# A change to a kernel

A Trainium2 kernel in Tile for eight cores. Each change is traced through the code before it is run; then its result is given, and at the end why.

## The inputs

From the reference program:

~~~python
D_MODEL = 2048
BATCH = 1
SEQ = 256
DEPTH = 1
GRID_W = 64
MEM_LEN = 256
EPS = 1e-6
NA_HEADS = 8
NA_HEAD_DIM = 128
NA_WIDTH = NA_HEADS * NA_HEAD_DIM
NA_ROWS_MAX = 8
NA_COLS = 16
MLA_HEADS = 8
MLA_Q_RANK = 512
MLA_KV_RANK = 256
MLA_NOPE_DIM = 128
MLA_ROPE_DIM = 64
MLA_V_DIM = 128
MLA_QK_DIM = MLA_NOPE_DIM + MLA_ROPE_DIM
MLA_WIDTH = MLA_HEADS * MLA_V_DIM
ROPE_THETA = 10000.0
Q_BLOCK = 128
D_MIX = NA_WIDTH + MLA_WIDTH
IN_WIDTH = 3 * NA_WIDTH + MLA_Q_RANK + MLA_KV_RANK + MLA_ROPE_DIM
X_HEADS = 4
X_HEAD_DIM = D_MODEL // X_HEADS
D_FF = ((8 * D_MODEL + 3 * 256 - 1) // (3 * 256)) * 256
kernel_name = "hybrid_natten_mla_encoder"
_drawn_inputs = setup_float32
def setup_float32(seed: int = 0) -> dict:
    key = jax.random.key(0)
    ks = jax.random.split(key, 24)
    def dense(k, shape, fan_in):
        return jax.random.normal(k, shape, jnp.float32) * (fan_in ** -0.5)
    def gain(k, shape):
        return 1.0 + 0.02 * jax.random.normal(k, shape, jnp.float32)
    L = DEPTH
    return {
        "x": jax.random.normal(ks[0], (BATCH, SEQ, D_MODEL), jnp.float32),
        "mem": jax.random.normal(ks[1], (BATCH, MEM_LEN, D_MODEL), jnp.float32),
        "ln_mix": gain(ks[2], (L, D_MODEL)),
        "w_in": dense(ks[3], (L, D_MODEL, IN_WIDTH), D_MODEL),
        "q_norm": gain(ks[4], (L, MLA_Q_RANK)),
        "kv_norm": gain(ks[5], (L, MLA_KV_RANK)),
        "w_uq": dense(ks[6], (L, MLA_Q_RANK, MLA_HEADS * MLA_QK_DIM), MLA_Q_RANK),
        "w_ukv": dense(ks[7], (L, MLA_KV_RANK, MLA_HEADS * (MLA_NOPE_DIM + MLA_V_DIM)), MLA_KV_RANK),
        "na_rpb": 0.1 * jax.random.normal(ks[8], (L, NA_HEADS, 2 * NA_ROWS_MAX - 1, 2 * NA_COLS - 1), jnp.float32),
        "na_out_norm": gain(ks[9], (L, NA_WIDTH)),
        "mla_out_norm": gain(ks[10], (L, MLA_WIDTH)),
        "w_out": dense(ks[11], (L, D_MIX, D_MODEL), D_MIX),
        "ln_mem": gain(ks[12], (L, D_MODEL)),
        "mem_norm": gain(ks[13], (L, D_MODEL)),
        "w_xq": dense(ks[14], (L, D_MODEL, D_MODEL), D_MODEL),
        "w_xk": dense(ks[15], (L, D_MODEL, D_MODEL), D_MODEL),
        "w_xv": dense(ks[16], (L, D_MODEL, D_MODEL), D_MODEL),
        "w_xo": dense(ks[17], (L, D_MODEL, D_MODEL), D_MODEL),
        "ln_ffn": gain(ks[18], (L, D_MODEL)),
        "w_gate": dense(ks[19], (L, D_MODEL, D_FF), D_MODEL),
        "w_up": dense(ks[20], (L, D_MODEL, D_FF), D_MODEL),
        "w_down": dense(ks[21], (L, D_FF, D_MODEL), D_FF),
        "final_norm": gain(ks[22], (D_MODEL,)),
    }
def setup_float32(seed=0):
    import zlib
    import numpy as np
    out = dict(_drawn_inputs(seed))
    spreads = {}
    factors = {'q_norm': 5.442,
     'kv_norm': 3.457,
     'na_out_norm': 5.333,
     'mla_out_norm': 5.487,
     'ln_mem': 8.0,
     'mem_norm': 8.0,
     'ln_ffn': 5.115,
     'final_norm': 2.828}
    for name, (base, spread) in spreads.items():
        noise = np.random.default_rng([zlib.crc32(name.encode()), seed]).standard_normal(out[name].shape)
        drawn = base * np.exp(spread * noise) if base else spread * noise
        out[name] = __import__('jax').numpy.asarray(drawn.astype(out[name].dtype))
    for name, factor in factors.items():
        out[name] = (out[name] * factor).astype(out[name].dtype)
    return out
def setup_inputs():
    return {k: jnp.asarray(v).astype(jnp.bfloat16) for k, v in setup_float32(0).items()}
~~~

## The kernel

This version passes the check below. Parts that the changes do not touch are left out, as marked.

~~~python
import numpy as np
from concourse import mybir, bass
F16 = mybir.dt.float16
F32 = mybir.dt.float32
BF = mybir.dt.bfloat16
AF = mybir.ActivationFunctionType
OP = mybir.AluOpType
AX = mybir.AxisListType
ALL = ("core_a", "core_b", "hbm")
EPS = 1e-6
def input_shard_spec():
    col = (None, None, ALL)
    return {
        "w_uq": col, "w_ukv": col, "w_out": col,
        "w_xq": col, "w_xk": col, "w_xv": col, "w_xo": col,
        "w_gate": col, "w_up": col, "w_down": (None, ALL, None),
        "na_rpb": (None, ALL, None, None),
        "na_out_norm": (None, ALL), "mla_out_norm": (None, ALL),
        "ln_mem": (None, ALL), "ln_ffn": (None, ALL),
    }
def _tables():
    i = np.arange(128)
# ... lines 23 to 25 left out
    rope = np.concatenate([np.tile(cos, (4, 1)), np.tile(np.concatenate([sin, -sin], 0), (2, 1))], 1)
# ... lines 27 to 31 left out
    R, p = i // 16, i % 16
# ... lines 33 to 36 left out
    J = np.zeros((128, 128), np.float16)
# ... lines 38 to 51 left out
def _pack(d):
    off, o = {}, 0
    for k, v in d.items():
        off[k] = (o, v.shape[1])
        o += v.shape[1]
    return np.concatenate(list(d.values()), 1), off
def kernel(tc, ins, outs):
    nc = tc.nc
    V, A, T, S, Q = nc.vector, nc.scalar, nc.tensor, nc.sync, nc.gpsimd
    rope_np, s8_np, d16 = _tables()
    b16, o16 = _pack(d16)
    t_rope = nc.inline_tensor(rope_np, name="tabrope")
# ... lines 64 to 66 left out
    G = [list(range(8))]
    W = {k: v[0] for k, v in ins.items() if k != "final_norm"}
    out = outs[0][0]
    SYNC = mybir.DependencyInfo(mybir.DependencyClass.Sync, mybir.DependencyReason.DATA)
    DEPTH = 4
    ET = mybir.EngineType
    ENG = {ET.PE, ET.Activation, ET.DVE, ET.Pool, ET.SP}
    with tc.sbuf_pool(name="perm", bufs=1) as PP, tc.psum_pool(name="ps", bufs=8) as PSP:
        def psum():
            return PSP.tile([128, 512], F32, name="psb", tag="psb")
        cur = [PP]
        def sb(shape, dt, name, tag=None):
            return cur[0].tile(shape, dt, name=name, tag=tag or name)
        c_all = sb([128, 8, 2, 256], F16, "c_all")
# ... lines 81 to 92 left out
        v_all = sb([128, 8, 2, 256], F16, "v_all")
        shared = [c_all, ssc, *y_all[0], *y_all[1], *ssy[0], *ssy[1], *u1_all, *ss1, *s_all, *ss2, *x2r, v_all]
        NS = 40
        with tc.collective(replica_groups=G, shared_outs=[t[:] for t in shared], sems=NS) as cc, tc.manual_schedule(engines=ENG):
            sems = list(cc.sems)
            def xch(dst, src, kind, pat):
                sem = sems.pop(0)
                inc = cc.remote_dma_broadcast_einops(dst, src, remote_sem=sem, **{kind: pat})
                cc.wait_inc(sem, inc, acquire=[dst])
            stream = []
            def wload(dst, src):
                d = S.dma_start(out=dst, in_=src)
                if len(stream) >= DEPTH:
                    tc.add_manual_dep(d.ins, stream[-DEPTH].ins.name, SYNC, reason="bounded DMA queue")
                stream.append(d)
            def rows(ap):
                return ap.rearrange("(k p) c -> p k c", p=128)
            def wload_k(tile, src, step):
                v = rows(src)
                n = v.shape[1]
                for k in range(0, n, step):
                    wload(tile[:, k:k + step, :], v[:, k:k + step, :])
# ... lines 115 to 119 left out
            def D(n):
                o, w = o16[n]
                return k16[:, o:o + w]
            w_out = sb([128, 16, 256], BF, "w_out")
            w_xq = sb([128, 16, 256], BF, "w_xq")
# ... lines 125 to 131 left out
            kxT = sb([128, 2, 256], F16, "kxT")
            def rsqrt(dst, src, scale=1.0):
                n = dst.shape[0]
                A.activation(dst, src, AF.Ln, bias=epst[0:n, :], scale=scale)
                A.activation(dst, dst, AF.Exp, scale=-0.5)
            def rstd_bcast(parts, sel, name):
                ps = psum()
                n = 0
                for ssd in parts:
                    w = ssd.shape[1]
                    T.matmul(ps[:, n:n + w], k8[:, sel, :], ssd, start=True, stop=True)
                    n += w
                r = sb([128, n], F32, name)
                rsqrt(r[:], ps[:, 0:n])
                return r
            def softmax_a(ps, name, scale=None):
                nm = sb([128, 1], F32, name + "nm")
                p = sb([128, 256], F16, name + "p")
                rs = sb([128, 1], F32, name + "rs")
                V.reduce_max(nm[:], ps[:, 0:256], axis=AX.X, negate=True)
                if scale is None:
                    A.activation(p[:], ps[:, 0:256], AF.Exp, bias=nm[:], accum_out=rs[:])
                else:
                    V.tensor_tensor(nm[:], nm[:], scale, op=OP.mult)
                    A.activation(p[:], ps[:, 0:256], AF.Exp, bias=nm[:], scale=scale, accum_out=rs[:])
                V.reciprocal(rs[:], rs[:])
                dg = sb([128, 128], F16, name + "dg")
                V.tensor_scalar(dg[:], id16[:], rs[:], None, op0=OP.mult)
                return p, dg, name
            def softmax_b(h):
                p, dg, name = h
                pt = psum()
                pT = sb([128, 2, 128], F16, name + "pT")
                for kt in range(2):
                    T.matmul(pt[:, kt * 128:(kt + 1) * 128], p[:, kt * 128:(kt + 1) * 128], dg[:], start=True, stop=True)
                V.tensor_copy(pT[:].rearrange("p a b -> p (a b)"), pt[:, 0:256])
                return pT
            def ssq_a(src, name):
                t = sb(list(src.shape), BF, "sq" + name)
                A.activation(t[:], src, AF.Square)
                return t
            def ssq_b(t, name, dst):
                shp = list(t.shape)
                ps = psum()
                w = shp[-1]
                if len(shp) == 3:
                    for c in range(shp[1]):
                        T.matmul(ps[0:1, 0:w], onesb[:], t[:, c, :], start=(c == 0), stop=(c == shp[1] - 1))
                else:
                    T.matmul(ps[0:1, 0:w], onesb[:], t[:], start=True, stop=True)
                r = sb([1, w], F32, "ssr" + name)
                cp = V.tensor_copy(r[:], ps[0:1, 0:w])
                xch(dst[:], r[:], "repeat", "R p t -> S (R p) t")
                return cp
            with tc.sbuf_pool(name="early", bufs=1) as EP, tc.sbuf_pool(name="early2", bufs=1) as EQ:
                cur[0] = EP
                w_c = EP.tile([128, 16, 128], BF, name="w_c")
                w_qkv = EP.tile([128, 3, 16, 128], BF, name="w_qkv")
                w_uq = EP.tile([128, 4, 192], BF, name="w_uq")
                w_ukv = EP.tile([128, 2, 256], BF, name="w_ukv")
                rope_t = EP.tile([128, 2, 256], F32, name="rope_t")
                brev = EP.tile([128, 2, 256], BF, name="brev")
                x_sb = EP.tile([128, 2, 2048], BF, name="x_sb", tag="xin")
                jk = u1_all[0][:].rearrange("p a b c -> p (a b c)").bitcast(BF)[:, 0:1024]
                grow = EP.tile([16, 128], BF, name="grow")
                grow2 = EP.tile([32, 128], BF, name="grow2")
                jk2 = u1_all[1][:].rearrange("p a b c -> p (a b c)").bitcast(BF)[:, 0:1024]
                w_xv = EQ.tile([128, 16, 256], BF, name="w_xv")
                warm = w_xv[:].rearrange("p a b -> p (a b)")
                ones32 = EP.tile([128, 128], F32, name="ones32")
                A.dma_start(out=id16[:], in_=t_id[:, :])
                for q in range(2):
                    for h in range(2):
                        wload(x_sb[:, q, h * 1024:(h + 1) * 1024], W["x"][q * 128:(q + 1) * 128, h * 1024:(h + 1) * 1024])
                        if q + h == 0:
                            S.dma_start(out=grow[:], in_=W["ln_mix"].rearrange("(k p) -> k p", p=128))
# ... lines 208 to 213 left out
                def warm_pe(n):
                    ps = psum()
                    for _ in range(n):
                        T.matmul(ps[:], warm[:, 0:128], warm[:, 0:512], start=True, stop=True)
                warm_pe(6)
                r0 = 0
# ... lines 220 to 225 left out
                    r0 += v.shape[0]
                spid = S.partition_id()
                coff = 3072 + (spid - spid // 7) * 128 - (spid // 6) * 64
                coff = nc.s_assert_within(coff, 3072, 3776, skip_runtime_bounds_check_because="pid is in range(8)")
                wload_k(w_c, W["w_in"][:, bass.ds(coff, 128)], 4)
                S.dma_start(out=k8[:].rearrange("p a b -> p (a b)"), in_=t_s8[:, :])
                wload_k(w_qkv[:, 0], W["w_in"][:, bass.ds(spid * 128, 128)], 4)
                wload(w_uq[:], rows(W["w_uq"]))
                wload(w_ukv[:], rows(W["w_ukv"]))
                def gains(src, n, dst):
                    ps = psum()
                    T.matmul(ps[:, 0:n], src[:], id16[0:n, 0:n], start=True, stop=True)
                    V.tensor_copy(dst, ps[:, 0:n])
                def transp(src, q, goff, dst, acts, mid=None):
                    for kg in range(4):
                        ps = psum()
                        for k in range(4):
                            T.matmul(ps[:, k * 128:(k + 1) * 128], src[:, q, (kg * 4 + k) * 128:(kg * 4 + k + 1) * 128], id16[:], start=True, stop=True)
                        nv = 4 - acts[kg]
                        if nv:
                            V.tensor_tensor(dst[:, kg * 4:kg * 4 + nv, q * 128:(q + 1) * 128], ps[:, 0:nv * 128].rearrange("p (a b) -> p a b", a=nv),
                                            g32[:, goff + kg * 4:goff + kg * 4 + nv].unsqueeze(2).broadcast_to([128, nv, 128]), op=OP.mult)
                        if mid is not None:
                            mid(kg)
                        for k in range(nv, 4):
                            kk = kg * 4 + k
                            A.activation(dst[:, kk, q * 128:(q + 1) * 128], ps[:, k * 128:(k + 1) * 128], AF.Copy, scale=g32[:, goff + kk:goff + kk + 1])
                class Stats:
                    def __init__(self, src, name):
                        self.src, self.name = src, name
                        self.s4 = sb([128, 2, 2], F32, "s4" + name)
                        self.s2 = sb([128, 2], F32, "s2" + name)
                    def half(self, q, h, dve=False):
                        v = self.src[:, q, h * 1024:(h + 1) * 1024]
                        if dve:
                            V.scalar_tensor_tensor(jk2, v, 1.0, v, op0=OP.mult, op1=OP.mult, accum_out=self.s4[:, q, h:h + 1])
                        else:
                            A.activation(jk, v, AF.Square, accum_out=self.s4[:, q, h:h + 1])
                    def sums(self):
                        V.tensor_tensor(self.s2[:], self.s4[:, :, 0], self.s4[:, :, 1], op=OP.add)
                        self.ds = EP.tile([128, 2, 128], F32, name="ds" + self.name, tag="ds")
                        for q in range(2):
                            V.tensor_scalar(self.ds[:, q, :], id32[:], self.s2[:, q:q + 1], None, op0=OP.mult)
                    def finish(self):
                        ps = psum()
                        T.matmul(ps[:, 0:256], ones32[:], self.ds[:].rearrange("p a b -> p (a b)"), start=True, stop=True)
                        self.row = EP.tile([128, 256], F32, name="Rr" + self.name)
                        rsqrt(self.row[:], ps[:, 0:256], 1.0 / 2048)
                        rsqrt(self.s2[:], self.s2[:], 1.0 / 2048)
                gains(grow, 16, g32[:, 0:16])
                xT = EQ.tile([128, 16, 256], F16, name="xT", tag="xT")
                stx = Stats(x_sb, "x")
                for q in range(2):
                    transp(x_sb, q, 0, xT, (0, 0, 0, 0) if q == 0 else (0, 0, 0, 4), lambda kg, q=q: stx.half(q, kg // 2) if kg % 2 == 0 else None)
                    if q == 0:
                        V.tensor_copy(id32[:], id16[:])
                gains(grow2, 32, g32[:, 16:48])
                stx.sums()
                gc = sb([128, 1], F32, "gc")
                vpid = V.partition_id()
# ... lines 286 to 289 left out
                for k in range(16):
                    T.matmul(psc[:, 0:256], w_c[:, k, :], xT[:, k, :], start=(k == 0), stop=(k == 15))
                    if k == 11:
                        stx.finish()
                c32 = sb([128, 256], F32, "c32")
                V.tensor_tensor(c32[:], psc[:, 0:256], stx.row[:], op=OP.mult)
                c_snd = sb([128, 2, 256], F16, "c_snd")
                A.activation(c_snd[:, 0, :], c32[:], AF.Copy, scale=gc[:])
                V.scalar_tensor_tensor(c_snd[:, 1, :], c32[:], gc[:], c_snd[:, 0, :], op0=OP.mult, op1=OP.subtract)
                sqc = ssq_a(c32[:], "c")
                xch(c_all[:], c_snd[:], "repeat", "R p h t -> S p R h t")
                mem_sb = EP.tile([128, 2, 2048], BF, name="mem_sb", tag="xin")
                for q in range(2):
                    for h in range(2):
                        wload(mem_sb[:, q, h * 1024:(h + 1) * 1024], W["mem"][q * 128:(q + 1) * 128, h * 1024:(h + 1) * 1024])
                qT = sb([128, 256], F16, "qT")
                kT = sb([128, 256], F16, "kT")
                vn = sb([128, 2, 128], F16, "vn")
                ps = psum()
                for k in range(8):
                    T.matmul(ps[:, 0:256], w_qkv[:, 0, k, :], xT[:, k, :], start=(k == 0), stop=False)
                ssr = ssq_b(sqc, "c", ssc)
                for k in range(8, 16):
                    T.matmul(ps[:, 0:256], w_qkv[:, 0, k, :], xT[:, k, :], start=False, stop=(k == 15))
                V.scalar_tensor_tensor(qT[:], ps[:, 0:256], 128 ** -0.5, stx.row[:], op0=OP.mult, op1=OP.mult)
                wload(rope_t[:].rearrange("p a b -> p (a b)"), t_rope[:, :])
                tc.add_manual_dep(stream[-1].ins, ssr.ins.name, SYNC, reason="send first")
                for j in (1, 2):
                    wload_k(w_qkv[:, j], W["w_in"][:, bass.ds(spid * 128 + j * 1024, 128)], 4)
                    if j == 1:
                        S.dma_start(out=k16[:], in_=t16[:, :])
                        for r in range(4):
                            S.dma_start(
                                out=brev[(r % 2) * 64:(r % 2) * 64 + 64, r // 2, :].rearrange("p (a b) -> p a b", a=4),
                                in_=bass.AP(ins["na_rpb"], 31 * (7 - r) - 48, [[1, 64], [31, 4], [1, 64]]))
                xo = EP.tile([128, 2, 256], BF, name="xo")
                wload(xo[:], rows(W["x"][:, bass.ds(spid * 256, 256)]))
                wload_k(w_out, W["w_out"], 4)
                w_xk = EQ.tile([128, 16, 256], BF, name="w_xk")
                wload_k(w_xk, W["w_xk"], 4)
                wload_k(w_xv, W["w_xv"], 4)
                wload_k(w_xq, W["w_xq"], 4)
                wload_k(w_xo, W["w_xo"], 4)
                for h, n in ((0, "w_gate"), (1, "w_up")):
                    wload_k(wga[:, h], W[n][:, 0:256], 4)
                memT = EQ.tile([128, 16, 256], F16, name="memT")
                stm = Stats(mem_sb, "m")
                for q in range(2):
                    transp(mem_sb, q, 16, memT, (0, 0, 2, 4))
                for q in range(2):
                    stm.half(q, 0)
                    stm.half(q, 1, True)
                stm.sums()
                def attn_out(q, m, pT, vt, g):
                    ps = psum()
                    for kt in range(2):
                        T.matmul(ps[:, 0:128], vt[:, kt, :], pT[:, kt, :], start=(kt == 0), stop=(kt == 1))
                    y = sb([128, 128], F16, f"y{q}{m}")
                    V.tensor_scalar(y[:], ps[:, 0:128], g, None, op0=OP.mult)
                    xch(y_all[q][m][:], y[:], "repeat", "R p t -> S p R t")
                    return ssq_a(ps[:, 0:128], f"y{q}{m}")
                cos, sin = rope_t[:, 0, :], rope_t[:, 1, :]
                def rope(E, src, name):
                    t = sb([128, 256], F32, name + "t")
                    u = sb([128, 256], F32, name + "u")
                    E.tensor_tensor(t[64:128, :], src[64:128, 0:256], cos[64:128, :], op=OP.mult)
                    E.tensor_tensor(u[64:96, :], src[96:128, 0:256], sin[96:128, :], op=OP.mult)
                    E.tensor_tensor(u[96:128, :], src[64:96, 0:256], sin[64:96, :], op=OP.mult)
                    E.tensor_tensor(t[64:128, :], t[64:128, :], u[64:128, :], op=OP.add)
                    return t
                kr32 = sb([128, 256], F32, "kr32")
                Q.tensor_tensor(kr32[64:128, :], c_all[64:128, 6, 0, :], c_all[64:128, 6, 1, :], op=OP.add)
                krot = rope(Q, kr32, "kr")
                kr = sb([128, 2, 256], F16, "kr")
                Q.tensor_copy(kr[64:128, 0, :], krot[64:128, :])
                Q.tensor_tensor(kr[64:128, 1, :], krot[64:128, :], kr[64:128, 0, :], op=OP.subtract)
                msk = sb([128, 2, 256], BF, "msk")
                for q in range(2):
                    Q.tensor_tensor(msk[:, q, :], brev[:, q, :], D("mask"), op=OP.add)
                def proj_T(w, k0, nk, c0, cn, p0=0):
                    ps = psum()
                    n = 0
                    for k in range(nk):
                        for h in range(2):
                            T.matmul(ps[p0:p0 + cn, 0:256], w[:, k, c0:c0 + cn], c_all[:, k0 + k, h, :], start=(n == 0), stop=(n == 2 * nk - 1))
                            n += 1
                    return ps
                psr = proj_T(w_uq, 0, 4, 128, 64, 64)
                Rkv = rstd_bcast([ssc[:]], 1, "Rkv")
                ps = psum()
                for kt in range(2):
                    T.matmul(ps[:, 2 * kt:2 * kt + 2], ssc[:, kt * 128:(kt + 1) * 128], k8[:, 0:2, 0], start=True, stop=True)
                RC = sb([128, 2, 2], F32, "RC")
                rsqrt(RC[:].rearrange("p a b -> p (a b)"), ps[:, 0:4])
                psk = proj_T(w_ukv, 4, 2, 0, 128)
                psq = proj_T(w_uq, 0, 4, 0, 128)
                stm.finish()
                qrot = rope(V, psr, "qr")
                kn = sb([128, 2, 256], F16, "kn")
                kn32 = sb([128, 256], F32, "kn32", tag="c32")
                qr = sb([128, 2, 256], F16, "qr")
                qn = sb([128, 2, 256], F16, "qn")
                V.tensor_tensor(kn32[:], psk[:, 0:256], Rkv[:], op=OP.mult)
                V.tensor_scalar(RC[:, :, 0], RC[:, :, 0], 192 ** -0.5, None, op0=OP.mult)
                A.activation(qr[64:128, 0, :], qrot[64:128, :], AF.Copy)
                A.activation(kn[:, 0, :], kn32[:], AF.Copy)
                A.activation(qn[:, 0, :], psq[:, 0:256], AF.Copy)
                V.tensor_tensor(qr[64:128, 1, :], qrot[64:128, :], qr[64:128, 0, :], op=OP.subtract)
                V.tensor_tensor(kn[:, 1, :], kn32[:], kn[:, 0, :], op=OP.subtract)
                V.tensor_tensor(qn[:, 1, :], psq[:, 0:256], qn[:, 0, :], op=OP.subtract)
                ps = psum()
                vm = sb([128, 2, 128], F16, "vm")
                for kt in range(2):
                    n = 0
                    for k in range(2):
                        for h in range(2):
                            T.matmul(ps[:, kt * 128:(kt + 1) * 128], c_all[:, 4 + k, h, kt * 128:(kt + 1) * 128], w_ukv[:, k, 128:256], start=(n == 0), stop=(n == 3))
                            n += 1
                    A.activation(vm[:, kt, :], ps[:, kt * 128:(kt + 1) * 128], AF.Copy, scale=RC[:, kt, 1:2])
                psm = []
                for q in range(2):
                    ps = psum()
                    qs = slice(q * 128, (q + 1) * 128)
                    hi = slice(64, 128)
                    mm = [(qn[:, 0, qs], kn[:, 0, :]), (qn[:, 0, qs], kn[:, 1, :]), (qn[:, 1, qs], kn[:, 0, :]),
                          (qr[hi, 0, qs], kr[hi, 0, :]), (qr[hi, 1, qs], kr[hi, 0, :]), (qr[hi, 0, qs], kr[hi, 1, :])]
                    for n, (l, r) in enumerate(mm):
                        T.matmul(ps[:, 0:256], l, r, start=(n == 0), stop=(n == len(mm) - 1))
                    psm.append(ps)
                hml = [softmax_a(psm[q], f"ml{q}", RC[:, q, 0:1]) for q in range(2)]
                ps = psum()
                for k in range(16):
                    T.matmul(ps[:, 0:256], w_qkv[:, 1, k, :], xT[:, k, :], start=(k == 0), stop=(k == 15))
                V.tensor_tensor(kT[:], ps[:, 0:256], stx.row[:], op=OP.mult)
                pTm = [softmax_b(hml[q]) for q in range(2)]
                sqml = [attn_out(q, 1, pTm[q], vm, gmla) for q in range(2)]
                psn = []
                for q in range(2):
                    ps = psum()
                    T.matmul(ps[:, 0:256], qT[:, q * 128:(q + 1) * 128], kT[:], start=True, stop=False)
                    T.matmul(ps[:, 0:256], D("J"), msk[:, q, :], start=False, stop=True)
                    psn.append(ps)
                hna = [softmax_a(psn[q], f"na{q}") for q in range(2)]
# ... lines 433 to 435 left out
                for q in range(2):
                    for k in range(16):
                        T.matmul(ps[:, q * 128:(q + 1) * 128], xT[:, k, q * 128:(q + 1) * 128], w_qkv[:, 2, k, :], start=(k == 0), stop=(k == 15))
                    A.activation(vn[:, q, :], ps[:, q * 128:(q + 1) * 128], AF.Copy, scale=stx.s2[:, q:q + 1])
                pT = [softmax_b(hna[q]) for q in range(2)]
                sqna = [attn_out(q, 0, pT[q], vn, gna) for q in range(2)]
                V.tensor_copy(sel32[:, 0, :], D("selh"))
                V.tensor_copy(sel32[:, 1, :], D("selsum"))
                for q in range(2):
                    ssq_b(sqna[q], f"y{q}0", ssy[q][0])
                pst = psum()
                for ct in range(2):
                    for q in range(2):
                        T.matmul(pst[:, ct * 256 + q * 128:ct * 256 + (q + 1) * 128], xo[:, q, ct * 128:(ct + 1) * 128], id16[:], start=True, stop=True)
                V.tensor_copy(xTo[:].rearrange("p a b -> p (a b)"), pst[:])
                cur[0] = PP
                def bc(r):
                    return r.unsqueeze(1).broadcast_to([128, 2, 128])
                def v2(ap):
                    return ap.rearrange("p (a b) -> p a b", a=2)
                x1 = [sb([128, 2, 128], F32, f"x1{q}") for q in range(2)]
                x2 = [sb([128, 2, 128], F32, f"x2{q}") for q in range(2)]
                def send_norm(xt, goff, dst, q, nm):
                    u = sb([128, 2, 128], F16, f"u{nm}{q}")
                    V.tensor_tensor(u[:], xt[:], g32[:, goff:goff + 2].unsqueeze(2).broadcast_to([128, 2, 128]), op=OP.mult)
                    xch(dst[:], u[:], "repeat", "R p c t -> S p R c t")
                    return ssq_a(xt[:], f"{nm}{q}")
                def out_mm(q, m):
                    ps = psum()
                    for ct in range(2):
                        for r in range(8):
                            T.matmul(ps[:, ct * 128:(ct + 1) * 128], w_out[:, m * 8 + r, ct * 128:(ct + 1) * 128],
                                     y_all[q][m][:, r, :], start=(r == 0), stop=(r == 7))
                    return ps
                def xk(dt):
                    ps = psum()
                    for k in range(16):
                        T.matmul(ps[:, 0:256], w_xk[:, k, dt * 128:(dt + 1) * 128], memT[:, k, :], start=(k == 0), stop=(k == 15))
                    V.scalar_tensor_tensor(kxT[:, dt, :], ps[:, 0:256], 512 ** -0.5, stm.row[:], op0=OP.mult, op1=OP.mult)
                vx = sb([128, 2, 256], F16, "vx")
                def xv(kt):
                    ps = psum()
                    for k in range(16):
                        T.matmul(ps[:, 0:256], memT[:, k, kt * 128:(kt + 1) * 128], w_xv[:, k, :], start=(k == 0), stop=(k == 15))
                    A.activation(vx[:, kt, :], ps[:, 0:256], AF.Copy, scale=stm.s2[:, kt:kt + 1])
                t1 = []
                for q in range(2):
                    ps = out_mm(q, 1)
                    Ry = rstd_bcast([ssy[q][1][:]], 2, f"Rm{q}")
                    t = sb([128, 2, 128], F32, f"t1{q}")
                    V.tensor_tensor(t[:], v2(ps[:, 0:256]), bc(Ry[:]), op=OP.mult)
                    V.tensor_tensor(t[:], t[:], xTo[:, :, q * 128:(q + 1) * 128], op=OP.add)
                    t1.append(t)
                sqa = []
                for q in range(2):
                    ps = out_mm(q, 0)
                    Ry = rstd_bcast([ssy[q][0][:]], 2, f"Rn{q}")
                    t2 = sb([128, 2, 128], F32, f"t2{q}", tag="t2")
                    V.tensor_tensor(t2[:], v2(ps[:, 0:256]), bc(Ry[:]), op=OP.mult)
                    V.tensor_tensor(x1[q][:], t1[q][:], t2[:], op=OP.add)
                    sqa.append(send_norm(x1[q], 42, u1_all[q], q, "a"))
                    if q == 1:
                        xk(0)
                    ssq_b(sqa[q], f"a{q}", ss1[q])
                xk(1)
                for q in range(2):
                    xv(q)
                xch(v_all[:], vx[:], "repeat", "R p k c -> S p R k c")
                def xq(q):
                    ps = psum()
                    for dt in range(2):
                        for k in range(16):
                            T.matmul(ps[:, dt * 128:(dt + 1) * 128], w_xq[:, k, dt * 128:(dt + 1) * 128], u1_all[q][:, k // 2, k % 2, :], start=(k == 0), stop=(k == 15))
                    R1 = rstd_bcast([ss1[q][:]], 3, f"R1{q}")
                    qx = sb([128, 2, 128], F16, f"qx{q}")
                    V.tensor_tensor(qx[:], v2(ps[:, 0:256]), bc(R1[:]), op=OP.mult)
                    return qx
                def scores(q, qx):
                    ps = psum()
                    for dt in range(2):
                        T.matmul(ps[:, 0:256], qx[:, dt, :], kxT[:, dt, :], start=(dt == 0), stop=(dt == 1))
                    sx = sb([128, 256], F32, f"sx{q}")
                    A.activation(sx[:], ps[:, 0:256], AF.Copy)
                    xch(s_all[q][:], sx[:], "rearrange", "R (S p) k -> S (R p) k")
                for q in range(2):
                    qx = xq(q)
                    scores(q, qx)
            with tc.sbuf_pool(name="late", bufs=1, reuse_waits="tile") as LP:
                wgb = LP.tile([128, 2, 16, 448], BF, name="wgb")
                w_d = LP.tile([128, 5, 2048], BF, name="w_d")
                w_d5 = LP.tile([128, 2, 512], BF, name="w_d5")
                for k in range(0, 16, 2):
                    for h, n in ((0, "w_gate"), (1, "w_up")):
                        wload(wgb[:, h, k:k + 2, :], rows(W[n][:, 256:704])[:, k:k + 2, :])
                wload(gfin[:], bass.AP(ins["final_norm"], 0, [[256, 8], [0, 16], [1, 256]]))
                for f in range(5):
                    for h in range(2):
                        wload(w_d[:, f, h * 1024:(h + 1) * 1024], W["w_down"][f * 128:(f + 1) * 128, h * 1024:(h + 1) * 1024])
                wd5 = W["w_down"][640:704, :].rearrange("p (a b c) -> p b a c", a=2, b=2)
                for h in range(2):
                    wload(w_d5[64 * h:64 * h + 64, :, :], wd5[:, h])
                hx = []
                for q in range(2):
                    ps = psum()
                    T.matmul(ps[:, 0:256], sel32[:, 0, :], s_all[q][:], start=True, stop=True)
                    hx.append(softmax_a(ps, f"xa{q}"))
                for q in range(2):
                    pT = softmax_b(hx[q])
                    ps = psum()
                    for d in range(16):
                        for kt in range(2):
                            T.matmul(ps[:, d * 16:(d + 1) * 16], v_all[:, d // 2, kt, (d % 2) * 128:(d % 2) * 128 + 128],
                                     pT[:, kt, (d // 4) * 32:(d // 4) * 32 + 16], start=(kt == 0), stop=(kt == 1))
                    o_s = sb([128, 16, 16], F16, f"o_s{q}")
                    V.tensor_copy(o_s[:].rearrange("p a b -> p (a b)"), ps[:, 0:256])
                    xch(o_all[q], o_s[:], "repeat", "R p d t -> S p R d t")
                sqb = []
                for q in range(2):
                    ps = psum()
                    for ct in range(2):
                        for d in range(16):
                            T.matmul(ps[:, ct * 128:(ct + 1) * 128], w_xo[:, d, ct * 128:(ct + 1) * 128], o_all[q][:, :, d, :], start=(d == 0), stop=(d == 15))
                    V.tensor_tensor(x2[q][:], v2(ps[:, 0:256]), x1[q][:], op=OP.add)
                    sq = send_norm(x2[q], 44, u2_all[q], q, "b")
                    ssq_b(sq, f"b{q}", ss2[q])
# ... lines 561 to 563 left out
                def gate_up(q):
                    R2 = []
                    def act(gp, up, np, nt, dsts):
# ... lines 567 to 570 left out
                        rb = R2[0][0:np, :].unsqueeze(1).broadcast_to([np, nt, 128])
                        rbu = rb if up[1] == 0 else R2[0][up[1]:up[1] + np, :].unsqueeze(1).broadcast_to([np, nt, 128])
                        V.tensor_tensor(g_, gp, rb, op=OP.mult)
                        A.activation(e_, g_, AF.Exp, scale=-1.0)
                        V.tensor_tensor(u_, up[0], rbu, op=OP.mult)
                        Q.tensor_tensor(u_, g_, u_, op=OP.mult)
                        A.activation(e_, e_, AF.Copy, bias=1.0)
                        V.reciprocal(e_, e_)
                        for d in dsts:
                            V.tensor_tensor(d, u_, e_, op=OP.mult)
                    def mm(ps, col, w, m0, mw, p0=0):
                        for k in range(16):
                            T.matmul(ps[p0:p0 + mw, col * 128:(col + 1) * 128], w[:, k, m0:m0 + mw], u2_all[q][:, k // 2, k % 2, :], start=(k == 0), stop=(k == 15))
                    def v3(ap):
                        return ap.rearrange("p (a b) -> p a b", b=128)
                    for gi in range(2):
                        ps = psum()
                        w, o = (wga, 0) if gi == 0 else (wgb, 0)
                        for h in range(2):
                            for m in range(2):
# ... lines 591 to 602 left out
                    act(v3(ps[0:64, 0:128]), (v3(ps[64:128, 0:128]), 64), 64, 1, [aT[q][0:64, 5:6, :], aT[q][64:128, 5:6, :]])
                def down(q, half, mid=None):
                    pp = [psum(), psum()]
                    last = q == 1 and half == 1
                    h0 = half * 1024
                    for i in range(2):
                        n = half * 2 + i
                        for f in range(5):
                            T.matmul(pp[i][:], aT[q][:, f, :], w_d[:, f, n * 512:(n + 1) * 512], start=(f == 0), stop=False)
                        if last:
                            T.matmul(pp[i][:], aT[q][64 * i:64 * i + 64, 5, :], w_d5[64 * i:64 * i + 64, half, :], start=False, stop=True)
                            if i == 0:
                                A.activation(part[q][:, h0:h0 + 512], pp[0][:], AF.Copy)
# ... lines 616 to 639 left out
                def final_b(q, h):
                    x3, ss3 = h
                    ps = psum()
                    T.matmul(ps[:, 0:1], sel32[:, 1, :], ss3[:], start=True, stop=True)
                    rsqrt(ss3[:], ps[:, 0:1])
                    fo = sb([128, 256], BF, f"fo{q}")
                    V.scalar_tensor_tensor(fo[:], x3[:], ss3[:], gfin[:], op0=OP.mult, op1=OP.mult)
                    xch(f_all[q], fo[:], "repeat", "R p n -> S p R n")
                    ov = out[q * 128:(q + 1) * 128, :].rearrange("(r p) (j n) -> j p r n", r=8, j=8)
                    for j in range(8):
                        (A if q == 1 and j % 2 else S).dma_start(out=ov[j], in_=f_all[q][16 * j:16 * j + 16, :, :])
# ... lines 651 to 667 left out
~~~

## The check

Each version is built for the chip and then run in the instruction-level simulator with its race detector on. The run must end, and the outputs must be finite and agree with the reference within bounds. A version can fail by a data race, a semaphore race, a deadlock, NaN or inf, wrong values, a read of memory that it has not written, or a refusal by the build. The simulator fills memory that was never written with NaN and refuses most reads of bytes that still belong to an earlier tile. Tile gives a tile its slot at its first write; tiles of one tag take their slots in the order in which the code first writes them, while other ready work may be reordered; a deadlock over slots is found when the kernel is built.

## Change 1, to the kernel above

~~~diff
--- before.py
+++ after.py
@@ -232,6 +232,7 @@
                 wload_k(w_qkv[:, 0], W["w_in"][:, bass.ds(spid * 128, 128)], 4)
                 wload(w_uq[:], rows(W["w_uq"]))
                 wload(w_ukv[:], rows(W["w_ukv"]))
+                wload(rope_t[:].rearrange("p a b -> p (a b)"), t_rope[:, :])
                 def gains(src, n, dst):
                     ps = psum()
                     T.matmul(ps[:, 0:n], src[:], id16[0:n, 0:n], start=True, stop=True)
@@ -299,9 +300,8 @@
                 sqc = ssq_a(c32[:], "c")
                 xch(c_all[:], c_snd[:], "repeat", "R p h t -> S p R h t")
                 mem_sb = EP.tile([128, 2, 2048], BF, name="mem_sb", tag="xin")
-                for q in range(2):
-                    for h in range(2):
-                        wload(mem_sb[:, q, h * 1024:(h + 1) * 1024], W["mem"][q * 128:(q + 1) * 128, h * 1024:(h + 1) * 1024])
+                for h in range(2):
+                    wload(mem_sb[:, 0, h * 1024:(h + 1) * 1024], W["mem"][0:128, h * 1024:(h + 1) * 1024])
                 qT = sb([128, 256], F16, "qT")
                 kT = sb([128, 256], F16, "kT")
                 vn = sb([128, 2, 128], F16, "vn")
@@ -312,8 +312,10 @@
                 for k in range(8, 16):
                     T.matmul(ps[:, 0:256], w_qkv[:, 0, k, :], xT[:, k, :], start=False, stop=(k == 15))
                 V.scalar_tensor_tensor(qT[:], ps[:, 0:256], 128 ** -0.5, stx.row[:], op0=OP.mult, op1=OP.mult)
-                wload(rope_t[:].rearrange("p a b -> p (a b)"), t_rope[:, :])
-                tc.add_manual_dep(stream[-1].ins, ssr.ins.name, SYNC, reason="send first")
+                for h in range(2):
+                    wload(mem_sb[:, 1, h * 1024:(h + 1) * 1024], W["mem"][128:256, h * 1024:(h + 1) * 1024])
+                    if h == 0:
+                        tc.add_manual_dep(stream[-1].ins, ssr.ins.name, SYNC, reason="send first")
                 for j in (1, 2):
                     wload_k(w_qkv[:, j], W["w_in"][:, bass.ds(spid * 128 + j * 1024, 128)], 4)
                     if j == 1:
@@ -323,23 +325,18 @@
                                 out=brev[(r % 2) * 64:(r % 2) * 64 + 64, r // 2, :].rearrange("p (a b) -> p a b", a=4),
                                 in_=bass.AP(ins["na_rpb"], 31 * (7 - r) - 48, [[1, 64], [31, 4], [1, 64]]))
                 xo = EP.tile([128, 2, 256], BF, name="xo")
+                wload_k(w_out, W["w_out"], 4)
                 wload(xo[:], rows(W["x"][:, bass.ds(spid * 256, 256)]))
-                wload_k(w_out, W["w_out"], 4)
                 w_xk = EQ.tile([128, 16, 256], BF, name="w_xk")
                 wload_k(w_xk, W["w_xk"], 4)
+                wload_k(w_xq, W["w_xq"], 4)
                 wload_k(w_xv, W["w_xv"], 4)
-                wload_k(w_xq, W["w_xq"], 4)
                 wload_k(w_xo, W["w_xo"], 4)
                 for h, n in ((0, "w_gate"), (1, "w_up")):
                     wload_k(wga[:, h], W[n][:, 0:256], 4)
                 memT = EQ.tile([128, 16, 256], F16, name="memT")
                 stm = Stats(mem_sb, "m")
-                for q in range(2):
-                    transp(mem_sb, q, 16, memT, (0, 0, 2, 4))
-                for q in range(2):
-                    stm.half(q, 0)
-                    stm.half(q, 1, True)
-                stm.sums()
+                transp(mem_sb, 0, 16, memT, (0, 0, 2, 4))
                 def attn_out(q, m, pT, vt, g):
                     ps = psum()
                     for kt in range(2):
@@ -363,9 +360,6 @@
                 kr = sb([128, 2, 256], F16, "kr")
                 Q.tensor_copy(kr[64:128, 0, :], krot[64:128, :])
                 Q.tensor_tensor(kr[64:128, 1, :], krot[64:128, :], kr[64:128, 0, :], op=OP.subtract)
-                msk = sb([128, 2, 256], BF, "msk")
-                for q in range(2):
-                    Q.tensor_tensor(msk[:, q, :], brev[:, q, :], D("mask"), op=OP.add)
                 def proj_T(w, k0, nk, c0, cn, p0=0):
                     ps = psum()
                     n = 0
@@ -376,27 +370,26 @@
                     return ps
                 psr = proj_T(w_uq, 0, 4, 128, 64, 64)
                 Rkv = rstd_bcast([ssc[:]], 1, "Rkv")
+                psq = proj_T(w_uq, 0, 4, 0, 128)
+                psk = proj_T(w_ukv, 4, 2, 0, 128)
                 ps = psum()
                 for kt in range(2):
                     T.matmul(ps[:, 2 * kt:2 * kt + 2], ssc[:, kt * 128:(kt + 1) * 128], k8[:, 0:2, 0], start=True, stop=True)
                 RC = sb([128, 2, 2], F32, "RC")
-                rsqrt(RC[:].rearrange("p a b -> p (a b)"), ps[:, 0:4])
-                psk = proj_T(w_ukv, 4, 2, 0, 128)
-                psq = proj_T(w_uq, 0, 4, 0, 128)
-                stm.finish()
-                qrot = rope(V, psr, "qr")
                 kn = sb([128, 2, 256], F16, "kn")
                 kn32 = sb([128, 256], F32, "kn32", tag="c32")
                 qr = sb([128, 2, 256], F16, "qr")
                 qn = sb([128, 2, 256], F16, "qn")
+                qrot = rope(V, psr, "qr")
+                A.activation(qr[64:128, 0, :], qrot[64:128, :], AF.Copy)
+                A.activation(qn[:, 0, :], psq[:, 0:256], AF.Copy)
                 V.tensor_tensor(kn32[:], psk[:, 0:256], Rkv[:], op=OP.mult)
+                V.tensor_tensor(qr[64:128, 1, :], qrot[64:128, :], qr[64:128, 0, :], op=OP.subtract)
+                A.activation(kn[:, 0, :], kn32[:], AF.Copy)
+                V.tensor_tensor(qn[:, 1, :], psq[:, 0:256], qn[:, 0, :], op=OP.subtract)
+                V.tensor_tensor(kn[:, 1, :], kn32[:], kn[:, 0, :], op=OP.subtract)
+                rsqrt(RC[:].rearrange("p a b -> p (a b)"), ps[:, 0:4])
                 V.tensor_scalar(RC[:, :, 0], RC[:, :, 0], 192 ** -0.5, None, op0=OP.mult)
-                A.activation(qr[64:128, 0, :], qrot[64:128, :], AF.Copy)
-                A.activation(kn[:, 0, :], kn32[:], AF.Copy)
-                A.activation(qn[:, 0, :], psq[:, 0:256], AF.Copy)
-                V.tensor_tensor(qr[64:128, 1, :], qrot[64:128, :], qr[64:128, 0, :], op=OP.subtract)
-                V.tensor_tensor(kn[:, 1, :], kn32[:], kn[:, 0, :], op=OP.subtract)
-                V.tensor_tensor(qn[:, 1, :], psq[:, 0:256], qn[:, 0, :], op=OP.subtract)
                 ps = psum()
                 vm = sb([128, 2, 128], F16, "vm")
                 for kt in range(2):
@@ -406,6 +399,9 @@
                             T.matmul(ps[:, kt * 128:(kt + 1) * 128], c_all[:, 4 + k, h, kt * 128:(kt + 1) * 128], w_ukv[:, k, 128:256], start=(n == 0), stop=(n == 3))
                             n += 1
                     A.activation(vm[:, kt, :], ps[:, kt * 128:(kt + 1) * 128], AF.Copy, scale=RC[:, kt, 1:2])
+                msk = sb([128, 2, 256], BF, "msk")
+                for q in range(2):
+                    Q.tensor_tensor(msk[:, q, :], brev[:, q, :], D("mask"), op=OP.add)
                 psm = []
                 for q in range(2):
                     ps = psum()
@@ -443,6 +439,7 @@
                 V.tensor_copy(sel32[:, 1, :], D("selsum"))
                 for q in range(2):
                     ssq_b(sqna[q], f"y{q}0", ssy[q][0])
+                transp(mem_sb, 1, 16, memT, (0, 0, 2, 4))
                 pst = psum()
                 for ct in range(2):
                     for q in range(2):
@@ -486,6 +483,10 @@
                     V.tensor_tensor(t[:], v2(ps[:, 0:256]), bc(Ry[:]), op=OP.mult)
                     V.tensor_tensor(t[:], t[:], xTo[:, :, q * 128:(q + 1) * 128], op=OP.add)
                     t1.append(t)
+                for q in range(2):
+                    stm.half(q, 0)
+                    stm.half(q, 1, True)
+                stm.sums()
                 sqa = []
                 for q in range(2):
                     ps = out_mm(q, 0)
@@ -495,12 +496,10 @@
                     V.tensor_tensor(x1[q][:], t1[q][:], t2[:], op=OP.add)
                     sqa.append(send_norm(x1[q], 42, u1_all[q], q, "a"))
                     if q == 1:
+                        stm.finish()
                         xk(0)
                     ssq_b(sqa[q], f"a{q}", ss1[q])
                 xk(1)
-                for q in range(2):
-                    xv(q)
-                xch(v_all[:], vx[:], "repeat", "R p k c -> S p R k c")
                 def xq(q):
                     ps = psum()
                     for dt in range(2):
@@ -519,7 +518,9 @@
                     xch(s_all[q][:], sx[:], "rearrange", "R (S p) k -> S (R p) k")
                 for q in range(2):
                     qx = xq(q)
+                    xv(q)
                     scores(q, qx)
+                xch(v_all[:], vx[:], "repeat", "R p k c -> S p R k c")
             with tc.sbuf_pool(name="late", bufs=1, reuse_waits="tile") as LP:
                 wgb = LP.tile([128, 2, 16, 448], BF, name="wgb")
                 w_d = LP.tile([128, 5, 2048], BF, name="w_d")
~~~

### Trace

1. The diff, hunk by hunk.
 - `rope_t` load moves up, next to `w_ukv`.
 - `mem_sb` (tag `xin`) loads split: q=0 stays, q=1 goes after the `qT` write. The manual dependency on `ssr` now hangs on the first q=1 load.
 - `w_out` is loaded before `xo`, and `w_xq` before `w_xv`.
 - `transp(mem_sb, 0, ...)` stays early; q=1 moves after `ssq_b(sqna...)`. The four `stm.half` calls and `stm.sums` move below the `t1` loop.
 - `msk` moves behind `vm`.
 - `psq`, `psk` and the RC bank swap order; the `qr/qn/kn` work and `rsqrt(RC)` are reordered.
 - `stm.finish()` moves to just before `xk(0)`.
 - `xv(q)` moves between `xq` and `scores`; the `v_all` exchange now follows both `s_all` exchanges.

2. `rope_t` early. It is an `EP` tile of its own tag, written by one DMA and read by `rope` much later. The write still precedes the first read under the same name, so nothing changes but the place in `stream` and the manual dependency on `ssr`, which this load no longer carries.

3. `mem_sb`. Tag `xin` with one buffer: its first write must wait for the readers of `x_sb` (the transposes and `stx.half`), all earlier in the code. Does the split leave q=1 unwritten before a read? `mem_sb[:, 1, ...]` is read by `transp(mem_sb, 1, ...)` and `stm.half(1, ...)`, both after the loads. The manual dependency points at `ssr`, the copy inside `ssq_b(sqc, ...)`, which needs matmuls on `t` and not this load. The next loads chain on `stream[-4]`, always an earlier load. No cycle appears.

4. Weight order. `w_xq` and `w_xv` are distinct tiles. `w_xv` is also `warm`; its load overwrites bytes read only by the early warm matmuls, as tracked on one tile. `xo` is still loaded before the transposition that feeds `xTo`. Closed.

5. PSUM order around `psr`, `Rkv`, `psq`, `psk`, RC. Tag `psb` has eight slots. Live in sequence: `psr`, the `Rkv` bank (freed by `rsqrt`), `psq`, `psk`, RC, then the `vm` bank: at most six. Drains: `psr` by `rope(V, ...)`, `psq` by ACT and DVE, `psk` by DVE, RC by `rsqrt` before the `vm` copies on ACT. DVE's `RC[:, :, 0]` scale waits for `rsqrt`, which waits for TensorE. ACT runs `qr`, `qn`, `kn`, then `rsqrt`; DVE's `kn[:, 1, :]` waits for ACT's `kn[:, 0, :]`, which waits for DVE's `kn32`, issued earlier. No ring of waits.

6. `msk`. Pool adds `brev` and `D("mask")`, both loaded by DMA before; the reader is the `T.matmul(ps[:, 0:256], D("J"), msk[:, q, :], ...)` later. No operand is in PSUM. Closed.

7. `transp(mem_sb, 1, ...)` writes `memT[:, :, 128:256]`, first read in `xk(0)`, later. `stm.s2`, `ds` and `row`: `sums` writes `ds` before `finish` reads it, and `finish` comes before `xk(0)` (which reads `stm.row`) and `xv` (which reads `stm.s2`). Tag `ds` was last held by the x statistics, long finished. Closed.

8. `v_all`. `NS = 40` semaphores are popped in code order; every core runs the same code, so the reordered pops match across cores. `vx` is complete before its send, and `v_all` is read only in the late pool after its `wait_inc`. Closed.

9. The moved `stm.half` calls and where their throwaway output goes. The lines are
 `jk = u1_all[0][:].rearrange(...).bitcast(BF)[:, 0:1024]`, `jk2 = u1_all[1][:]...`,
 `A.activation(jk, v, AF.Square, accum_out=...)` and `V.scalar_tensor_tensor(jk2, v, 1.0, v, ...)`.
 So ACT writes 2048 bytes per partition of `u1_all[0]`, and DVE the same of `u1_all[1]`. Both tiles are in `shared`: every core writes into every core's copy by `xch(dst[:], u[:], "repeat", "R p c t -> S p R c t")` in `send_norm(x1[q], 42, u1_all[q], q, "a")`. Question: what keeps a peer's write out of the local copy until the local scratch writes are done?

10. Before the change. On core S the halves stood before the whole of the attention. ACT's queue is strict FIFO by the Trainium skill's PSUM page, and each `ssq_a` of a y tile comes behind the halves on ACT; its result goes through TensorE and DVE into `ssy`. DVE's `jk2` writes stood before the DVE copies that feed those `ssy` sends. A peer R needs S's `ssy[0][0]` and `ssy[0][1]` for its `x1[0]`, hence its u1 send came after S's scratch writes.

11. After the change, on core S: `ssq_b(sqna[q], f"y{q}0", ssy[q][0])` for q=0,1 sends the last values peers need; then the q=1 transposition, `xTo`, the two `t1` trips, and only then `stm.half(0,0)` on `jk`, `stm.half(0,1,True)` on `jk2`, `stm.half(1,0)`, `stm.half(1,1,True)`.

 On peer R: `x1[0]` needs `y_all[0][*]`, `ssy[0][*]` and its own `xTo`, plus what precedes in its queues (`t1` for q=1 and its own halves). From S it needs y and `ssy` parts, all sent by S before S's halves. So R can finish `x1[0]` and write its share of S's `u1_all[0]` while S is still in `t1` or in the halves. The same holds for `u1_all[1]`, with `ssy[1][0]` as the last thing asked of S.

12. Could another wait close it? `cc.wait_inc(sem, inc, acquire=[dst])` in S guards S's later reads of `u1_all`; it tells R nothing. Tile's dependency of S's own send upon S's halves orders S's share, not R's. Between S's `ssy[1][0]` and R's `u1_all[0]` send no message goes from S to R: `out_mm(q, 0)` and `rstd_bcast` read only earlier exchanges. The engines are independent, and cores more so. The similar speed of the cores is no ordering. The x statistics keep their early place and remain covered by the `c_all` and later exchanges.

13. Consequence. ACT's write of `jk` and a peer's DMA write overlap in `u1_all[0]` with no order; likewise DVE's `jk2` in `u1_all[1]`. If the scratch lands last, squares of `mem` stand in place of normalised x1 and `xq` is wrong; if first, the values are right, but the accesses stay unordered for the detector.

14. Weighing. Loads, PSUM slots, semaphores and new reads all close. The one open place is the scratch in `u1_all` used after the last message that held peers back. It holds on every schedule as an unordered pair, while wrong values need a particular timing. The forecast is a data race on `u1_all[0]` or `u1_all[1]`, reported before any comparison of outputs.

Verdict before the run: it fails with a data race (chance of passing: 6 in 100).

### Result

The version failed with a data race.

~~~text
concourse.bass_interp.WorkerRaceCondition: Worker process crashed during simulation: 2 (exit code 1), 3 (exit code 1), 4 (exit code 1), 5 (exit code 1), 7 (exit code 1), 8 (exit code 1)
Worker 2 raised bass_rust.RaceCondition: Multi-core race on u1_all0_110: prior op issued by core 1, current op issued by core 0 (detected on core 1)
WRITE(u1_all0_110) without proper synchronization with prior op WRITE(u1_all0_110) which is core 1 Activation instruction #52, but this WRITE is only synchronized with core 1 Activation instructions through #39.
Prior Instruction I-777 : ACT Activation wait:S[Activation_88]>=50 out=[dt.bfloat16@u1_all0_110_set:[[2048, 128], [1, 1024]], dt.float32@s4m_387_set+2:[[4, 128], [1, 1]]] in=[dt.bfloat16@mem_sb_310_set+2048:[[4096, 128], [1, 1024]], 0, 1, 0] func=ActivationFunctionType.Square  update:S[Activation_88]++1 layer=timed_kernel
Current Instruction I-810 :  PL RemoteDMABroadcastHostgenTriggerAnt wait:S[DVE_88]>=80 out=[dt.float16@u1_all0_110_set:[[2048, 128], [1, 2048]]] in=[dt.float16@ua0_808_set:[[256, 128], [1, 256]]] contiguous_bytes=512 remote_sem=111 remote_sem_name=collective_10_88 local_sem_update=SyncUpdate(sync_type='semaphore', id=164, ant_name='DMAHOSTGEN3_88', update_mode='sem-add-imm', update_value=16, update_reg=None) src_stride_d=0 src_stride_i=262144 src_stride_j=0 dst_stride_s=512 dst_stride_i=262144 dst_stride_j=0 dim_i=128 dim_j=1 dst_shared=False cce=0 cce_dtype=0 replica_group_size=8 port_peer_on [cut]
Prior Instruction Traceback:
File "kernel.py", line 487, in kernel
stm.half(q, 0)
File "kernel.py", line 264, in half
A.activation(jk, v, AF.Square, accum_out=self.s4[:, q, h:h + 1])
Current Instruction Traceback:
File "kernel.py", line 497, in kernel
sqa
~~~

## Trying a fix

Step 11 found it. I-777 is core 1's `stm.half(1, 0)` scratch write (Activation #52); I-810 is core 0's `u1_all[0]` push, ordered only through core 1's #39. `jk2` repeats the slip in `u1_all[1]`. Both need local scratch: `xT`, dead after the `vn` matmuls.

~~~diff
--- before.py
+++ after.py
@@ -196,5 +196,4 @@
                 grow = EP.tile([16, 128], BF, name="grow")
                 grow2 = EP.tile([32, 128], BF, name="grow2")
-                jk2 = u1_all[1][:].rearrange("p a b c -> p (a b c)").bitcast(BF)[:, 0:1024]
                 w_xv = EQ.tile([128, 16, 256], BF, name="w_xv")
                 warm = w_xv[:].rearrange("p a b -> p (a b)")
@@ -484,4 +483,6 @@
                     V.tensor_tensor(t[:], t[:], xTo[:, :, q * 128:(q + 1) * 128], op=OP.add)
                     t1.append(t)
+                xflat = xT[:].rearrange("p a b -> p (a b)")
+                jk, jk2 = xflat[:, 0:1024], xflat[:, 1024:2048]
                 for q in range(2):
                     stm.half(q, 0)
~~~

No peer writes `xT`, and its last printed readers are the `vn` matmuls, whose completion Tile makes the scratch writes await. ACT and DVE use disjoint 2048-byte ranges, so no space is added; squares of `mem` fit float16. The x statistics keep `u1_all[0]` at their early, covered place. Left are aliases of `o_all` or `u2_all` in left-out lines, and a second fault from the later `v_all` send. Both seem less likely than a pass. Chance of passing: 88 in 100.

The patched version passed the check.

The run confirms that the patched version is free of reported races and agrees with the reference; it was not run on a chip. The patch cures the fault: all `mem` scratch lies in a tile that no peer writes, and the late statistics, loads and exchanges stay as changed. Its order after the `vn` matmuls costs no printed part of the change. The `jk2` half was not tested alone.

## Why change 1 failed

The rule, from the message: two writes to the same bytes need an order between them. Where the scratch write is to come before a peer's push, that order has to reach the sender through something this core sends after its last scratch write; `acquire` holds only this core's own later accesses. Before the change the y and `ssy` sends followed the halves and carried it.

A chip can be harmed too (not run): the cores' engines run independently, so a lagging core could overwrite arrived u1 data with squares, which `xq` then reads.

The trace in hindsight. The forecast was right, and for the right cause. Steps 9 to 12 decided it, and they hold. Step 13 has one slip that does not touch the verdict: `u1_all` holds x1 times the gain from `g32`, not a normalised x1, since the factor `R1` is applied only in `xq`. The result settles the open doubt for `u1_all[0]`, with ACT as the writer. The matching `jk2` pair on `u1_all[1]` (steps 9, 11 and 13) is not named by the message, but follows from the same order of the code; the patched version moves that scratch as well.

To carry over. When a computation that uses a shared receive buffer as scratch is moved later, or a push into that buffer earlier, check that each peer's push onto the scratch bytes still depends on a message sent after the last scratch write to them; the receiver's own acquire does not hold the sender.
